# A change to a kernel

A Trainium2 kernel in raw Bass. Each change is traced through the code before it is run; then its result is given, and at the end why.

## The inputs

From the reference program:

~~~python
D_MODEL = 1024
BATCH = 1
SEQ = 512
DEPTH = 1
DEC_BATCH = 8
DEC_SEQ = 8
PAST_LEN = 2048
PAGE_SIZE = 128
R_HEAD_DIM = 64
R_HEADS = D_MODEL // (2 * R_HEAD_DIM)
R_WIDTH = R_HEADS * R_HEAD_DIM
DECAY_LORA = 64
AAA_LORA = 64
GATE_LORA = 128
LNX_EPS = 64e-5
F_HEAD_DIM = 64
F_HEADS = D_MODEL // (2 * F_HEAD_DIM)
F_WIDTH = F_HEADS * F_HEAD_DIM
Q_BLOCK = 128
N_EXPERTS = 64
TOP_K = 6
N_GROUPS = 8
TOPK_GROUPS = 4
EXPERT_FF = 256
SHARED_FF = 256
ROUTED_SCALE = 2.5
NORM_EPS = 1e-6
OFF_R = 0
OFF_K = OFF_R + R_WIDTH
OFF_V = OFF_K + R_WIDTH
OFF_WLO = OFF_V + R_WIDTH
OFF_ALO = OFF_WLO + DECAY_LORA
OFF_GLO = OFF_ALO + AAA_LORA
R_COLS = OFF_GLO + GATE_LORA
OFF_FQ = R_COLS
OFF_FK = OFF_FQ + F_WIDTH
OFF_FV = OFF_FK + F_WIDTH
OFF_FF = OFF_FV + F_WIDTH
OFF_GR = OFF_FF + F_HEADS
OFF_GF = OFF_GR + D_MODEL
IN_COLS = OFF_GF + D_MODEL
kernel_name = 'rwkv7_fox_moe_adaln_step'
F32 = jnp.float32
~~~

The reference program's inputs, by name, type and shape:

~~~text
x_prompt: float32 [1, 512, 1024]
x_sample: float32 [8, 8, 1024]
c_prompt: float32 [1, 1024]
c_sample: float32 [8, 1024]
cache_k: float32 [160, 128, 8, 64]
cache_v: float32 [160, 128, 8, 64]
cache_logf: float32 [160, 128, 8]
page_table: int32 [8, 16]
state_wkv: float32 [8, 8, 64, 64]
state_shift: float32 [8, 1024]
w_ada: float32 [1024, 6144]
b_ada: float32 [6144]
norm1_g: float32 [1024]
w_in: float32 [1024, 5384]
mu_shift: float32 [1792]
w0: float32 [512]
w_w2: float32 [64, 512]
a0: float32 [512]
w_a2: float32 [64, 512]
w_g2: float32 [128, 512]
k_k: float32 [512]
k_a: float32 [512]
r_k: float32 [8, 64]
lnx_w: float32 [512]
lnx_b: float32 [512]
b_f: float32 [8]
w_br_r: float32 [512, 1024]
w_br_f: float32 [512, 1024]
w_out: float32 [1024, 1024]
norm2_g: float32 [1024]
w_router: float32 [1024, 64]
e_bias: float32 [64]
w_exp_gate: float32 [64, 1024, 256]
w_exp_up: float32 [64, 1024, 256]
w_exp_down: float32 [64, 256, 1024]
w_sh_gate: float32 [1024, 256]
w_sh_up: float32 [1024, 256]
w_sh_down: float32 [256, 1024]
normf_g: float32 [1024]
~~~

## The kernel

This version passes the check below. Parts that the changes do not touch are left out, as marked.

~~~python
from contextlib import ExitStack
import numpy as np
import concourse.bass as bass
from concourse import mybir
ALU = mybir.AluOpType
ACT = mybir.ActivationFunctionType
AX = mybir.AxisListType
F32 = mybir.dt.float32
I32 = mybir.dt.int32
U32 = mybir.dt.uint32
D = 1024
DC = D // 128
NP_ = 512
NB = 8
NS = 8
NSM = NB * NS
NT = NP_ + NSM
NTP = NP_ // 128
NTT = NTP + 1
# ... lines 20 to 30 left out
NE = 64
TOPK = 6
EFF = 256
ROUTED_SCALE = 2.5
# ... lines 35 to 41 stand in the diff
       'state_wkv', 'state_shift', 'w_ada', 'b_ada', 'norm1_g', 'w_in', 'mu_shift', 'w0', 'w_w2', 'a0', 'w_a2',
       'w_g2', 'k_k', 'k_a', 'r_k', 'lnx_w', 'lnx_b', 'b_f', 'w_br_r', 'w_br_f', 'w_out', 'norm2_g', 'w_router',
       'e_bias', 'w_exp_gate', 'w_exp_up', 'w_exp_down', 'w_sh_gate', 'w_sh_up', 'w_sh_down', 'normf_g']
OUTS = [('y_prompt', (1, NP_, D)), ('y_sample', (NB, NS, D)), ('k_prompt', (1, NP_, H, HD)),
# ... lines 46 to 50 left out
def build(nc, t, o):
    ctx = ExitStack()
    with ctx:
        ARENA = 53100
        arena = ctx.enter_context(nc.sbuf_tensor("arena", [128, ARENA], F32))
        psum = ctx.enter_context(nc.psum_tensor("psum", [128, 8, 512], F32))
        def view(off, *dims):
            n = int(np.prod(dims))
            assert off + n <= ARENA, (off, dims)
            a = arena[:, off:off + n]
            if len(dims) == 2:
                a = a.rearrange("p (a b) -> p a b", a=dims[0])
            elif len(dims) == 3:
                a = a.rearrange("p (a b c) -> p a b c", a=dims[0], b=dims[1])
            return a
# ... lines 66 to 70 left out
        def sem(name):
            return ctx.enter_context(nc.semaphore(name))
        def scratch(name, shape, dt=F32):
            return nc.dram_tensor(name, shape, dt).ap()
        ident, ones = take(128), take(128)
# ... lines 76 to 89 left out
        ss, rstd = take(8), take(8)
# ... lines 91 to 106 left out
        small0 = at[0]
# ... lines 108 to 162 left out
        x1 = view(QKV0, NTT, D)
        bc2 = view(PM0, 3, 2, D)
        h2 = view(small0 + 2 * 2304, NTT, D)
        h2D = scratch("h2D", (NT, D))
# ... lines 167 to 172 left out
        def route(*dims):
            a = view(rt[0], *dims)
            rt[0] += int(np.prod(dims))
            assert rt[0] <= PM0 + RCH * NT
            return a
        score, biased, masked = route(NTT, NE), route(NTT, NE), route(NTT, NE)
        top8, gtop, gscore, gmask, gpen = route(NTT, 8, 8), route(NTT, 8), route(NTT, 8), route(NTT, 8), route(NTT, 8)
        gidx_u, gidx = route(NTT * 8).bitcast(U32).rearrange("p (a b) -> p a b", a=NTT), route(NTT, 8)
        geq = route(NTT, 8, 4)
        etop, eidx_u, eidx = route(NTT, 8), route(NTT * 8).bitcast(U32).rearrange("p (a b) -> p a b", a=NTT), route(NTT, 8)
        onehot, prod = route(NTT, TOPK, NE), route(NTT, TOPK, NE)
        chosen, rank, over = route(NTT, NE), route(NTT, NE), route(NTT, NE)
# ... lines 185 to 203 stand in the diff
        sile, acte, acteT = [[view(PM0 + 2048 + 256 * (2 * j + k), 256) for k in range(2)] for j in range(3)]
        acteT = [a.rearrange("p (c s) -> p c s", c=2) for a in acteT]
        ykb = [view(ring0 + 6144 * k, TOPK, D) for k in range(2)]
        g2b, nfb = view(small0 + 9728, 2, D), view(small0 + 9728 + 2048, D)
        rho, khat, vT = PM[:, 0:NPAIR], PM[:, NPAIR:2 * NPAIR], PM[:, 2 * NPAIR:3 * NPAIR]
        modD = scratch("modD", (NB + 1, 6 * D))
# ... lines 210 to 230 left out
        sq1, ms1, sqrt1, h_ready = sem("sq1"), sem("ms1"), sem("sqrt1"), sem("h_ready")
        tr1, ev1 = sem("tr1"), sem("ev1")
# ... lines 233 to 258 left out
        sc_out, nw_ps, nw_out = sem("sc_out"), sem("nw_ps"), sem("nw_out")
        vq_mm, ot_ps, yf_out = sem("vq_mm"), sem("ot_ps"), sem("yf_out")
        br_landed, mg_ps, mg_sg, mg_out = sem("br_landed"), sem("mg_ps"), sem("mg_sg"), sem("mg_out")
# ... lines 262 to 267 stand in the diff
        hx_v = sem("hx_v")
        y_a = sem("y_a")
        y_stored, idx_g, idx_s = [sem(f"y_stored{k}") for k in range(2)], sem("idx_g"), sem("idx_s")
# ... lines 271 to 277 stand in the diff
            return 14 * i + 2 * m + g + 1
        def lvp(i, m, g):
            return 12 * i + 2 * (m - 1) + g + 1
# ... lines 281 to 287 left out
        def _(sp):
            def load(dst, src, s):
                sp.dma_start(dst, src).then_inc(s, 16)
            def store(dst, src, s=out_sem):
                sp.dma_start(dst, src).then_inc(s, 16)
            load(cT[:, 0, :], t['c_prompt'].rearrange("b (p c) -> p (b c)", c=DC), c_landed)
            load(cT[:, 1:NB + 1, :], t['c_sample'].rearrange("b (p c) -> p b c", c=DC), c_landed)
            def weights(n):
                kind, j = blocks[n]
# ... lines 297 to 300 left out
                if kind == "ada":
                    src = t['w_ada'].rearrange("(p c) n -> p c n", c=DC)[:, :, 512 * j:512 * j + 512]
                elif kind == "in":
                    a, b = in_cols[j]
                    slot = slot[:, :, 0:b - a]
                    src = t['w_in'].rearrange("(p c) n -> p c n", c=DC)[:, :, a:b]
                elif kind == "gate":
                    src = t['w_in'].rearrange("(p c) n -> p c n", c=DC)[:, :, j:j + 512]
                elif kind == "out":
                    src = t['w_out'].rearrange("(c p) n -> p c n", p=128)[:, :, 512 * j:512 * j + 512]
                elif kind == "shared":
                    slot = slot.rearrange("p c n -> p (c n)")
                    load(slot[:, 0:2048].rearrange("p (c n) -> p c n", c=DC), t['w_sh_gate'].rearrange("(p c) n -> p c n", c=DC), w_landed[n % 3])
                    slot, src = slot[:, 2048:4096].rearrange("p (c n) -> p c n", c=DC), t['w_sh_up'].rearrange("(p c) n -> p c n", c=DC)
                elif kind == "down":
                    slot = slot.rearrange("p c n -> p (c n)")
                    load(slot[:, 2048:2560].rearrange("p (c n) -> p c n", c=DC), t['w_router'].rearrange("(p c) n -> p c n", c=DC), w_landed[n % 3])
                    slot, src = slot[:, 0:2048].rearrange("p (c n) -> p c n", c=2), t['w_sh_down'].rearrange("(p c) n -> p c n", c=2)
# ... lines 319 to 340 left out
            sp.wait_ge(h_ready, NTP)
            store(o['shift_prompt'], x_all[127:128, NTP - 1, :], shift_out)
            sp.wait_ge(h_ready, NTT)
# ... lines 344 to 372 left out
            for p in range(NPAIR):
                for half in range(2):
                    sp.wait_ge(w_out_, 2 + 2 * p + half)
# ... lines 376 to 420 left out
            for k, j in enumerate((2, 3, 4)):
                load(bc2[:, k, 0, :], modD[0:1, j * D:j * D + D].broadcast_to([128, D]), bc_landed)
                for b in range(NB):
                    load(bc2[8 * b:8 * b + 8, k, 1, :],
                         modD[b + 1:b + 2, j * D:j * D + D].broadcast_to([8, D]), bc_landed)
            for n in range(25, 28):
                weights(n)
            for i in range(NTT):
                sp.wait_ge(h_ready, 5 + i + 1)
                store(h2D[128 * i:128 * i + tile_rows(i)], h2[0:tile_rows(i), i, :], mod_stored)
            load(ebias, t['e_bias'].rearrange("(a n) -> a n", a=1).broadcast_to([128, NE]), eb_landed)
# ... lines 432 to 441 stand in the diff
            def load_gate_up(e, u):
                for k, name in enumerate(('w_exp_gate', 'w_exp_up')):
# ... lines 444 to 450 stand in the diff
                e = expert(u, u)
                load_gate_up(e, u)
                load_down(e, u)
            with sp.Fori(0, rest + 2, 2) as i:
# ... lines 455 to 460 left out
            sp.wait_ge(sd_out, 5 + rest + 4)
# ... lines 462 to 465 left out
            for u in range(2):
                sp.wait_ge(y_stored[u], (rest + 4) * 8)
            for i in range(NTT):
# ... lines 469 to 472 left out
                if i >= 1:
                    sp.wait_ge(h_ready, 10 + i)
                    store(o['y_prompt'][0, 128 * (i - 1):128 * i], x1[:, i - 1, :])
            sp.wait_ge(h_ready, 10 + NTT)
# ... lines 477 to 479 left out
        def _(pool):
            params = [(mu_c, 'mu_shift'), (w0c, 'w0'), (a0c, 'a0'), (kkc, 'k_k'), (kac, 'k_a'), (rkc, 'r_k'),
                      (lwc, 'lnx_w'), (lbc, 'lnx_b')]
            for dst, name in params:
                src = t[name] if name != 'r_k' else t[name].rearrange("h d -> (h d)")
                pool.dma_start(dst, src.rearrange("(c p) -> p c", p=128)).then_inc(par_landed, 16)
# ... lines 486 to 488 left out
            def then(ins):
                n[0] += 1
                ins.then_inc(order_pool, 1)
                pool.wait_ge(order_pool, n[0])
# ... lines 493 to 516 left out
            for i in range(NTT):
                T = tile_rows(i)
                for m in range(levels(i)):
                    for g in range(2):
# ... lines 521 to 528 left out
                        pool.tensor_tensor(ML[g][0:T, :, 0:T], AT[0:T, 4 * g:4 * g + 4, 0:T],
                                           level[0:T, m, 0:T].unsqueeze(1).broadcast_to([T, 4, T]), ALU.mult).then_inc(ml_done, 1)
            pool.wait_ge(pg_ids, 16)
            pool.wait_ge(yr_done, NPAIR)
            pool.indirect_dma_start(lf_pages.rearrange("g s h -> g (s h)"), None, t['cache_logf'].rearrange("n s h -> n (s h)"),
                                    bass.IndirectOffsetOnAxis(page_ids, 0)).then_inc(lf_landed, 16)
            pool.wait_ge(h_ready, 5 + NTT)
            then(pool.iota(iota64, [[1, NE]], base=0, channel_multiplier=0, allow_small_or_imprecise_dtypes=True))
            then(pool.iota(iota_p, [[1, 1]], base=0, channel_multiplier=1, allow_small_or_imprecise_dtypes=True))
            then(pool.iota(payload.rearrange("p (i k a) -> p i k a", i=NTT, k=TOPK)[:, :, :, 0:1], [[128, NTT], [0, TOPK], [0, 1]], base=0,
# ... lines 539 to 544 stand in the diff
            pool.memset(fill, NOWHERE).then_inc(pool_route, 1)
            pool.wait_ge(slot_filled, 16)
# ... lines 547 to 555 stand in the diff
            then(pool.memset(hg[1], 0.0))
# ... lines 557 to 586 stand in the diff
            def then(ins):
                n[0] += 1
                ins.then_inc(order_act, 1)
                act.wait_ge(order_act, n[0])
            signalled = {at_ex.name: 32}
            def done(ins, s):
                signalled[s.name] = signalled.get(s.name, 0) + 1
                ins.then_inc(s, 1)
                act.wait_ge(s, signalled[s.name])
# ... lines 596 to 603 left out
            act.activation(rstd, rstd, ACT.Sqrt).then_inc(sqrt1, 1)
            for i in range(NTT + 1):
                T = tile_rows(i) if i < NTT else NB
                for half in range(2):
                    act.wait_ge(tr1, 2 * i + half + 1)
                    src = psum[:, 2 + 2 * (i % 2) + half, 0:4 * T].rearrange("p (c s) -> p c s", c=4)
                    dst = hT[:, 4 * half:4 * half + 4, :]
                    act.activation(dst[:, :, 128 * i:128 * i + T] if i < NTT else dst[:, :, NT:], src, ACT.Copy).then_inc(ev1, 1)
            act.wait_ge(shift_out, 16 * (NB + 1))
            act.wait_ge(dve_const, 1)
            for m in range(RCH + 2 * NPAIR):
                act.wait_ge(pj_ps, m + 1)
                a, b = psum[:, 2 * (m % 3), :], psum[:, 2 * (m % 3) + 1, 0:NCOL - NP_]
                if m < RCH:
# ... lines 618 to 623 left out
                    act.activation(rs[:, :, 0], b[:, NSM:], ACT.Copy).then_inc(pj_out, 1)
                else:
# ... lines 626 to 628 left out
                    act.activation(dst[:, k, NP_:], b[:, 0:NSM], ACT.Copy, scale=scale).then_inc(pj_out, 1)
# ... lines 630 to 640 left out
            for q in range(3 * NPAIR):
                act.wait_ge(lora_ps, q + 1)
                p, k = q // 3, q % 3
                for a, b, bank in ((0, NP_, 2 * (q % 3)), (NP_, NT, 2 * (q % 3) + 1)):
                    src = psum[:, bank, 0:b - a]
# ... lines 646 to 668 left out
            for i in range(NTT):
                T = tile_rows(i)
                for p in range(NPAIR):
                    act.wait_ge(tm_ps, 4 * i + p + 1)
                    act.activation(TM[0:T, p].rearrange("s a b -> s (a b)"), psum[0:T, p % 2, 0:384], ACT.Copy).then_inc(tm_out, 1)
                for m in range(1, levels(i)):
                    for g in range(2):
# ... lines 676 to 678 left out
                        act.activation(TP[g][0:T, :, 0:T], psum[0:T, 4 + g, :].rearrange("s (h t) -> s h t", h=4)[:, :, 0:T],
                                       ACT.Copy).then_inc(p_out, 1)
# ... lines 681 to 696 left out
            for q in range(1 + 2 * NPAIR):
                act.wait_ge(w_ps, q + 1)
                dst = prompt_state if q == 0 else (KK if q % 2 else AA)[0:HD, (q - 1) // 2, 0:512]
                act.activation(dst, psum[0:HD, 6 + q % 2, :], ACT.Copy).then_inc(w_out_, 1)
# ... lines 701 to 708 left out
            for j in range(NTP * H):
# ... lines 710 to 715 left out
                if j >= 1:
# ... lines 717 to 720 left out
                    act.activation(PTb[(j - 1) % 2][:, 0:kw], psum[:, 2 + (j - 1) % 2, 0:kw], ACT.Copy).then_inc(at_pt, 1)
            act.wait_ge(at_tp, NTP * H)
            act.activation(PTb[1], psum[:, 3, :], ACT.Copy).then_inc(at_pt, 1)
            def evacuate_keys(q):
                for j in range(4 * q, 4 * q + 4, 2):
# ... lines 726 to 728 left out
                    act.activation(KTb[0], psum[:, 0, :], ACT.Copy).then_inc(kte[0], 1)
            act.wait_ge(x_ps, H)
            for b in range(NB + 1):
# ... lines 732 to 741 left out
                if b >= 1:
                    for m in range(3):
# ... lines 744 to 747 left out
                        act.activation(PTs[(b - 1) % 2].rearrange("s a b -> s (a b)")[0:r, 512 * m:512 * m + w],
                                       psum[0:r, 5 + (3 * (b - 1) + m) % 2, 0:w], ACT.Copy).then_inc(at_pt, 1)
# ... lines 750 to 772 left out
            act.activation(rstd, rstd, ACT.Sqrt).then_inc(sqrt1, 1)
            for i in range(NTT):
                T = tile_rows(i)
                for half in range(2):
                    act.wait_ge(tr1, 12 + 2 * i + half + 1)
                    src = psum[:, 2 * (i % 2) + half, 0:4 * T].rearrange("p (c s) -> p c s", c=4)
                    act.activation(hT[:, 4 * half:4 * half + 4, 128 * i:128 * i + T], src, ACT.Copy).then_inc(ev1, 1)
            act.wait_ge(pool_route, 1)
            for i in range(NTT):
                T = tile_rows(i)
                act.wait_ge(lg_ps, i + 1)
                act.activation(score[0:T, i, :], psum[0:T, 6 + i % 2, 0:NE], ACT.Sigmoid).then_inc(f_act, 1)
            for i in range(NTT):
                T = tile_rows(i)
                act.wait_ge(sg_ps, i + 1)
                if i >= 2:
                    act.wait_ge(sg_mul, i - 1)
                act.activation(sil_s[i % 2][0:T], psum[0:T, 4 + i % 2, 0:EFF], ACT.Silu).then_inc(sg_act, 1)
                act.wait_ge(sg_tr, i + 1)
                if i >= 2:
                    act.wait_ge(sd_ps, i - 1)
                act.activation(actT_s[i % 2][:, :, 0:T], psum[:, 6, 0:2 * T].rearrange("p (c s) -> p c s", c=2), ACT.Copy).then_inc(sg_at, 1)
            def turned_rows(item, u, first=False):
# ... lines 796 to 817 stand in the diff
            silu(0, 0, True)
            turned_rows(1, 1, True)
            silu(1, 1, True)
# ... lines 821 to 842 left out
            for i in range(NTT):
# ... lines 844 to 847 left out
                act.activation(rstd[0:r, i:i + 1], rstd[0:r, i:i + 1], ACT.Sqrt).then_inc(sqrt1, 1)
        @block.vector
        def _(dve):
            n = [0]
            def then(ins):
                n[0] += 1
                ins.then_inc(order_dve, 1)
                dve.wait_ge(order_dve, n[0])
            signalled = {h_ready.name: NTT, at_oe.name: 16, lf_done.name: 1}
            def done(ins, s):
                signalled[s.name] = signalled.get(s.name, 0) + 1
                ins.then_inc(s, 1)
                dve.wait_ge(s, signalled[s.name])
# ... lines 861 to 900 left out
            dve.tensor_scalar(rstd, ss, 1.0 / D, EPS, ALU.mult, ALU.add).then_inc(ms1, 1)
# ... lines 902 to 904 left out
            for i in range(NTT):
                r, kind = tile_rows(i), i // NTP
                x = x_all[0:r, i, :]
                then(dve.scalar_tensor_tensor(x, x, rstd[0:r, i:i + 1], bcast[0:r, kind, 1, :], ALU.mult, ALU.mult))
                dve.tensor_tensor(x, x, bcast[0:r, kind, 0, :], ALU.add).then_inc(h_ready, 1)
# ... lines 910 to 970 left out
            for i in range(NTT):
                T = tile_rows(i)
# ... lines 973 to 978 left out
                for m in range(levels(i)):
                    for g in range(2):
# ... lines 981 to 988 left out
                        if m < levels(i) - 1:
                            for k in range(2):
                                dst = TIg[g][0:T, 2 * k:2 * k + 2, :, 0:T]
                                src = psum[0:T, (6, 0)[g] + k, :].rearrange("s (h a t) -> s h a t", h=2, a=2)[:, :, :, 0:T]
# ... lines 993 to 1119 left out
            for half in range(2):
                for i in range(NTT):
                    r, kind, q = tile_rows(i), i // NTP, NTT * half + i
                    dve.wait_ge(xo_ps, q + 1)
                    c = slice(512 * half, 512 * half + 512)
                    then(dve.tensor_tensor(xo_tmp[0:r], psum[0:r, q % 4, :], bc2[0:r, 0, kind, c], ALU.mult))
                    done(dve.tensor_tensor(x1[0:r, i, c], x1[0:r, i, c], xo_tmp[0:r], ALU.add), x1_done)
            dve.wait_ge(sq1, 5 + NTT)
            dve.tensor_scalar(rstd, ss, 1.0 / D, EPS, ALU.mult, ALU.add).then_inc(ms1, 1)
            dve.wait_ge(sqrt1, 1 + 1)
# ... lines 1130 to 1137 stand in the diff
                if i >= 2:
                    dve.wait_ge(sg_tr, i - 1)
                dve.tensor_tensor(act_s[i % 2][0:T], sil_s[i % 2][0:T], psum[0:T, 4 + i % 2, EFF:2 * EFF], ALU.mult).then_inc(sg_mul, 1)
# ... lines 1141 to 1145 left out
                dve.tensor_copy(h2[0:T, i, 512:], psum[0:T, 1 + 2 * (i % 2), :]).then_inc(sd_out, 1)
# ... lines 1147 to 1174 left out
            done(dve.tensor_tensor(chosen, chosen, valid[:, 0:NTT].unsqueeze(2).broadcast_to([128, NTT, NE]), ALU.mult), chosen_done)
            then(dve.tensor_tensor(prod, onehot, score.unsqueeze(2).broadcast_to([128, NTT, TOPK, NE]), ALU.mult))
            then(dve.tensor_reduce(wsel, prod, AX.X, ALU.add))
            then(dve.tensor_reduce(wsum[:, 0:NTT], wsel, AX.X, ALU.add))
            then(dve.reciprocal(wsum[:, 0:NTT], wsum[:, 0:NTT]))
            then(dve.tensor_scalar(wsum[:, 0:NTT], wsum[:, 0:NTT], ROUTED_SCALE, None, ALU.mult))
            then(dve.tensor_tensor(wsel, wsel, wsum[:, 0:NTT].unsqueeze(2).broadcast_to([128, NTT, TOPK]), ALU.mult))
# ... lines 1182 to 1224 stand in the diff
            turned_rows(1, 1, True)
            product(1, 1, True)
            turned_rows(2, 0)
# ... lines 1228 to 1243 left out
            for i in range(NTT):
                r, kind = tile_rows(i), i // NTP
# ... lines 1246 to 1255 left out
                dve.tensor_scalar(rstd[0:r, i:i + 1], ss[0:r, i:i + 1], 1.0 / D, EPS, ALU.mult, ALU.add).then_inc(ms1, 1)
                dve.wait_ge(sqrt1, 2 + i + 1)
                then(dve.reciprocal(rstd[0:r, i:i + 1], rstd[0:r, i:i + 1]))
                dve.scalar_tensor_tensor(x, x, rstd[0:r, i:i + 1], nfb[0:r], ALU.mult, ALU.mult).then_inc(h_ready, 1)
        @block.tensor
        def _(pe):
# ... lines 1262 to 1273 left out
            for i in range(NTT + 1):
                T = tile_rows(i) if i < NTT else NB
                if i < NTT:
                    pe.wait_ge(h_ready, i + 1)
                if i >= 2:
                    pe.wait_ge(ev1, 2 * (i - 1))
                for c in range(DC):
                    src = x_all[0:T, i, c::DC] if i < NTT else sstate[:, c::DC]
# ... lines 1282 to 1284 left out
            pe.wait_ge(ev1, 2 * (NTT + 1))
# ... lines 1286 to 1350 left out
            for i in range(NTT):
                T = tile_rows(i)
# ... lines 1353 to 1478 left out
            for q in range(1 + 2 * NPAIR):
# ... lines 1480 to 1483 left out
                for k in range(4):
                    p = (q - 1) // 2
                    b = 4 * ((q - 1) % 2) + k
                    src = Sst[:, k, :] if q == 0 else rho[:, p, 64 * b:64 * b + 64]
# ... lines 1488 to 1552 left out
            def sample_scores(b):
# ... lines 1554 to 1574 left out
                pe.matmul(dst, ident[0:64, 0:64], neg_new[0:64, b, :], start=False, stop=True).then_inc(nw_ps, 1)
# ... lines 1576 to 1639 left out
            for i in range(NTT):
                T = tile_rows(i)
                pe.wait_ge(h_ready, 5 + i + 1)
# ... lines 1643 to 1649 stand in the diff
            w, wd = landed(26).rearrange("p c n -> p (c n)"), landed(27).rearrange("p c n -> p (c n)")
            for i in range(NTT):
                T = tile_rows(i)
                if i >= 2:
                    pe.wait_ge(f_act, 2 + i - 1)
                for c in range(DC):
                    ins = pe.matmul(psum[0:T, 6 + i % 2, 0:NE], hT[:, c, 128 * i:128 * i + T], wd[:, 2048 + NE * c:2048 + NE * c + NE],
# ... lines 1657 to 1659 left out
            for i in range(NTT):
                T = tile_rows(i)
                if i >= 2:
                    pe.wait_ge(sg_mul, i - 1)
# ... lines 1664 to 1668 left out
                pe.wait_ge(sg_mul, i + 1)
                if i >= 1:
                    pe.wait_ge(sg_at, i)
# ... lines 1672 to 1674 left out
                pe.wait_ge(sg_at, i + 1)
                if i >= 2:
                    pe.wait_ge(sd_out, i - 1)
# ... lines 1678 to 1682 left out
            pe.wait_ge(sd_out, NTT)
# ... lines 1684 to 1690 left out
            for i in range(NTT):
                ins = pe.matmul(psum[:, 1, 0:NE], ones, chosen[:, i, :], start=(i == 0), stop=(i == NTT - 1))
            ins.then_inc(rk_ps, 1)
            def turn_rows(item, u, landed, first=False):
                pe.wait_ge(hg_landed[u], landed)
# ... lines 1696 to 1703 stand in the diff
                pe.wait_ge(hx_v, item + 1)
# ... lines 1705 to 1721 stand in the diff
                pe.wait_ge(dn_landed[u], landed)
# ... lines 1723 to 1732 stand in the diff
            turn_rows(0, 0, 16, True)
            gate_up(0, 0, 32, True)
            turn_rows(1, 1, 16)
            gate_up(1, 1, 32, True)
# ... lines 1737 to 1756 left out
    arrays, ins, outs = {}, {}, {}
# ... lines 1758 to 1760 left out
        ins[name] = nc.dram_tensor(f"in_{name}", a.shape, _mybir.dt.from_np(a.dtype), kind="ExternalInput").ap()
# ... lines 1762 to 1766 left out
~~~

## The check

Each version is built for the chip and then run in the instruction-level simulator with its race detector on. The run must end, and the outputs must be finite and agree with the reference within bounds. A version can fail by a data race, a semaphore race, a deadlock, NaN or inf, wrong values, a read of memory that it has not written, or a refusal by the build. The simulator fills memory that was never written with NaN and refuses most reads of bytes that still belong to an earlier tile. The race detector takes semaphore waits and drains, with what follows from them, as order. Queue order serves between TensorE's matmuls and transposes, except in the row-tile case below; on another engine it does not order a compute instruction's write after an earlier compute instruction's read, whatever the distance. It also counts as data races, when nothing orders them, two engines on one PSUM bank and 32-partition quadrant, reads included; two matmuls from different row tiles of one tiling mode into one bank and quadrant; and two Pool instructions in which different Q7 cores both read or both write the same 16 partitions, the cores being counted from each operand's start partition. A wait on an engine's compute instruction covers its earlier compute instructions. Most reads of SBUF or PSUM bytes last written under another tensor's name are refused, padding included.

## Change 1, to the kernel above

~~~diff
--- before.py
+++ after.py
@@ -35,7 +35,7 @@
 EPS = 1e-6
 LNX_EPS = 64e-5
 DECAY_MAX = float(np.exp(-0.5))
-MAXI = NE + (NT * TOPK) // 128 + 3
+NITER = NE // 2 + (NT * TOPK) // 128 + 3
 NOWHERE = 100000
 BIG = 1e30
 INS = ['x_prompt', 'x_sample', 'c_prompt', 'c_sample', 'cache_k', 'cache_v', 'cache_logf', 'page_table',
@@ -185,19 +185,25 @@
         count, ntile, tile_end, tile_start, cmp_i = route(NE), route(NE), route(NE), route(NE), route(NE)
         wsum, valid, iota64, ebias = route(8), route(8), route(NE), route(NE)
         posf = route(NTT, TOPK)
-        item_f, item_i, n_i, iota_p = route(1), route(1).bitcast(I32), route(1).bitcast(I32), route(1)
-        fill = route(2 * MAXI).bitcast(I32)
+        item_f, item_i, n_i, iota_p = route(2), route(2).bitcast(I32), route(1).bitcast(I32), route(1)
+        half_p = route(1)
+        fill = route(3 * NITER).bitcast(I32)
+        key, top_key = route(NE), route(8)
+        wide, inv_width, width_rows = route(NE), route(NE), route(NE)
+        sel2, nt2, end2, start2 = route(2, NE), route(2, NE), route(2, NE), route(2, NE)
         keep = small0 + 3000
         wsel = view(keep, NTT, TOPK)
         pos_i = view(keep + 30, NTT * TOPK).bitcast(I32)
         payload = view(keep + 60, NTT * TOPK * 2).bitcast(I32)
-        slots = view(keep + 120, 2 * MAXI).bitcast(I32)
-        g_idx, s_idx = [view(keep + 320 + 2 * k, 1).bitcast(I32) for k in range(2)], [view(keep + 324 + 2 * k, 1).bitcast(I32) for k in range(2)]
-        slotD = scratch("slotD", (128 * MAXI, 2), I32)
+        slots = [view(keep + 120 + 2 * NITER * k, 2 * NITER).bitcast(I32) for k in range(2)]
+        g_idx, s_idx = [view(keep + 400 + 2 * k, 1).bitcast(I32) for k in range(2)], [view(keep + 404 + 2 * k, 1).bitcast(I32) for k in range(2)]
+        slotD = scratch("slotD", (192 * NITER, 2), I32)
         itemD = scratch("itemD", (1, 136), I32)
         ykD = scratch("ykD", (NT * TOPK, D))
         hg = [view(CONST + 1024 * k, D) for k in range(2)]
         hgT = [view(CONST + 2048 + 1024 * k, DC, 128) for k in range(2)]
+        h2p = view(small0, D)
+        hgT_n = hgT[1].rearrange("p c s -> p (c s)")[:, 0:512].rearrange("p (c s) -> p c s", c=4)
         wgu = [view(ring0 + 6144 * k, 2, DC, EFF) for k in range(2)]
         wdn = [view(ring0 + 6144 * k + 4096, 2, D) for k in range(2)]
         ye = [view(PM0 + 1024 * k, D) for k in range(2)]
@@ -262,6 +268,7 @@
         xo_ps, x1_done = sem("xo_ps"), sem("x1_done")
         sg_ps, sg_act, sg_mul, sg_tr, sg_at, sd_ps, sd_out = sem("sg_ps"), sem("sg_act"), sem("sg_mul"), sem("sg_tr"), sem("sg_at"), sem("sd_ps"), sem("sd_out")
         lg_ps, chosen_done, slots_in, tables, slot_filled = sem("lg_ps"), sem("chosen_done"), sem("slots_in"), sem("tables"), sem("slot_filled")
+        slots_wide = sem("slots_wide")
         eb_landed, slot_set, slots_landed, items_stored, pool_route = sem("eb_landed"), sem("slot_set"), sem("slots_landed"), sem("items_stored"), sem("pool_route")
         hg_landed = [sem(f"hg_landed{k}") for k in range(2)]
         gu_landed, dn_landed = [sem(f"gu_landed{k}") for k in range(2)], [sem(f"dn_landed{k}") for k in range(2)]
@@ -271,7 +278,7 @@
         yk_landed = [sem(f"yk_landed{k}") for k in range(2)]
         def n_items(eng):
             eng.wait_ge(items_stored, 32)
-            return eng.value_load(itemD[0:1, 128:129], min_val=24, max_val=(NT * TOPK + 127 * NE) // 128 - 4)
+            return eng.value_load(itemD[0:1, 128:129], min_val=2 * ((NT * TOPK) // 128) - 4, max_val=2 * (NE // 2 + (NT * TOPK) // 128) - 4)
         def levels(i):
             return 7 if i < NTP else 3
         def lv(i, m, g):
@@ -432,10 +439,12 @@
             sp.wait_ge(pool_route, 1)
             store(slotD.rearrange("(p i) k -> p (i k)", p=128), fill, slot_filled)
             sp.wait_ge(tables, 1)
-            store(itemD[0:1, 0:128].rearrange("a p -> p a"), item_i, items_stored)
+            store(itemD[0:1, 0:128].rearrange("a (j u) -> (a j) u", u=2), item_i[0:64], items_stored)
             store(itemD[0:1, 128:129], n_i[0:1, :], items_stored)
             sp.wait_ge(slot_set, 16 * NTT * TOPK)
-            load(slots, slotD.rearrange("(p i) k -> p (i k)", p=128), slots_landed)
+            load(slots[0], slotD[0:128 * NITER].rearrange("(p i) k -> p (i k)", p=128), slots_landed)
+            for k in range(2):
+                load(slots[1][64 * k:64 * k + 64], slotD[128 * NITER:].rearrange("(p i) k -> p (i k)", p=64), slots_landed)
             def expert(item, u):
                 e = sp.value_load(itemD[0:1, bass.ds(item, 1)], min_val=0, max_val=NE - 1)
                 return e
@@ -444,7 +453,11 @@
                     load(wgu[u][:, k:k + 1].rearrange("p a c n -> p a (c n)"),
                          t[name][bass.ds(e, 1)].rearrange("e (p c) n -> p e (c n)", c=DC), gu_landed[u])
             def load_down(e, u):
-                load(wdn[u].rearrange("p c n -> p (c n)").unsqueeze(1), t['w_exp_down'][bass.ds(e, 1)].rearrange("e (p c) n -> p e (c n)", c=2), dn_landed[u])
+                src = t['w_exp_down'][bass.ds(e, 1)]
+                if u == 0:
+                    load(wdn[0].rearrange("p c n -> p (c n)").unsqueeze(1), src.rearrange("e (p c) n -> p e (c n)", c=2), dn_landed[0])
+                else:
+                    load(wdn[1].unsqueeze(1), src.rearrange("e (c p) n -> p e c n", c=2), dn_landed[1])
             sp.wait_ge(sd_ps, NTT)
             rest = n_items(sp)
             for u in range(2):
@@ -539,6 +552,8 @@
                            channel_multiplier=1))
             then(pool.iota(payload.rearrange("p (i k a) -> p i k a", i=NTT, k=TOPK)[:, :, :, 1:2], [[128 * TOPK, NTT], [1, TOPK], [0, 1]], base=0,
                            channel_multiplier=TOPK))
+            then(pool.memset(half_p[0:64], 0.0))
+            then(pool.memset(half_p[64:128], 1.0))
             then(pool.memset(valid, 1.0))
             then(pool.memset(valid[64:128, NTP:NTP + 1], 0.0))
             then(pool.memset(score.rearrange("p a b -> p (a b)"), 0.5))
@@ -547,9 +562,10 @@
             pool.wait_ge(slots_in, 1)
             for k in range(NTT * TOPK):
                 pool.indirect_dma_start(slotD, bass.IndirectOffsetOnAxis(pos_i[:, k:k + 1], 0), payload[:, 2 * k:2 * k + 2], None,
-                                        bounds_check=128 * MAXI - 1, oob_is_err=False).then_inc(slot_set, 16)
+                                        bounds_check=192 * NITER - 1, oob_is_err=False).then_inc(slot_set, 16)
             rest = n_items(pool)
-            pool.wait_ge(slots_landed, 16)
+            pool.wait_ge(slots_landed, 48)
+            pool.wait_ge(slots_wide, 1)
             pool.wait_ge(sg_ps, NTT)
             pool.wait_ge(lg_ps, NTT)
             then(pool.memset(hg[0], 0.0))
@@ -557,30 +573,42 @@
             def gather(item, u, first=False):
                 if not first:
                     pool.wait_ge(tr1, 22 + item - 1)
-                pool.tensor_copy(g_idx[u], slots[:, bass.ds(item * 2, 1)]).then_inc(idx_g, 1)
+                pool.tensor_copy(g_idx[u], slots[u][:, bass.ds(item - u, 1)]).then_inc(idx_g, 1)
                 pool.wait_ge(idx_g, item + 1)
-                pool.indirect_dma_start(hg[u], None, h2D, bass.IndirectOffsetOnAxis(g_idx[u], 0),
-                                        bounds_check=item + (NT - 1), oob_is_err=False).then_inc(hg_landed[u], 16)
+                if u == 0:
+                    pool.indirect_dma_start(hg[0], None, h2D, bass.IndirectOffsetOnAxis(g_idx[0], 0),
+                                            bounds_check=item + (NT - 1), oob_is_err=False).then_inc(hg_landed[0], 16)
+                else:
+                    pool.indirect_dma_start(hg[1][:, 0:512], None, h2D.rearrange("t (s d) -> (t s) d", s=2), bass.IndirectOffsetOnAxis(g_idx[1], 0),
+                                            bounds_check=item + (2 * NT - 1), oob_is_err=False).then_inc(hg_landed[1], 16)
             def scatter(item, u, stored):
                 if stored is not None:
                     pool.wait_ge(y_stored[u], stored)
-                pool.tensor_copy(s_idx[u], slots[:, bass.ds(item * 2 + 1, 1)]).then_inc(idx_s, 1)
+                pool.tensor_copy(s_idx[u], slots[u][:, bass.ds(item - u + 1, 1)]).then_inc(idx_s, 1)
                 pool.wait_ge(idx_s, item + 1)
                 pool.wait_ge(y_a, item + 1)
                 pool.wait_ge(sd_out, 5 + item + 1)
-                pool.indirect_dma_start(ykD, bass.IndirectOffsetOnAxis(s_idx[u], 0), ye[u], None,
-                                        bounds_check=item + (NT * TOPK - 1), oob_is_err=False).then_inc(y_stored[u], 16)
+                if u == 0:
+                    pool.indirect_dma_start(ykD, bass.IndirectOffsetOnAxis(s_idx[0], 0), ye[0], None,
+                                            bounds_check=item + (NT * TOPK - 1), oob_is_err=False).then_inc(y_stored[0], 16)
+                else:
+                    pool.indirect_dma_start(ykD.rearrange("t (s d) -> (t s) d", s=2), bass.IndirectOffsetOnAxis(s_idx[1], 0), ye[1][:, 0:512], None,
+                                            bounds_check=item + (2 * NT * TOPK - 1), oob_is_err=False).then_inc(y_stored[1], 16)
             gather(0, 0, True)
             gather(1, 1, True)
             gather(2, 0)
+            gather(3, 1)
+            gather(4, 0)
             scatter(0, 0, None)
-            gather(3, 1)
+            gather(5, 1)
             scatter(1, 1, None)
-            with pool.Fori(2, rest + 4, 2) as i:
-                gather(i + 2, 0)
+            with pool.Fori(2, rest + 2, 2) as i:
+                gather(i + 4, 0)
                 scatter(i, 0, i * 8)
-                gather(i + 3, 1)
+                gather(i + 5, 1)
                 scatter(i + 1, 1, i * 8)
+            scatter(rest + 2, 0, (rest + 2) * 8)
+            scatter(rest + 3, 1, (rest + 2) * 8)
         @block.scalar
         def _(act):
             n = [0]
@@ -796,22 +824,28 @@
                 act.wait_ge(tr1, 22 + item + 1)
                 if not first:
                     act.wait_ge(sg_ps, 5 + item - 1)
-                act.activation(hgT[u][:, 0:4, :].rearrange("p c s -> p (c s)"), psum[:, 0, :], ACT.Copy).then_inc(ev1, 1)
+                if u == 0:
+                    act.activation(hgT[0][:, 0:4, :].rearrange("p c s -> p (c s)"), psum[:, 0, :], ACT.Copy).then_inc(ev1, 1)
+                else:
+                    act.activation(hgT_n[:, 0:2, :].rearrange("p c s -> p (c s)"), psum[:, 0, 0:256], ACT.Copy).then_inc(ev1, 1)
             def silu(item, u, first=False):
                 act.wait_ge(sg_ps, 5 + item + 1)
                 if not first:
                     act.wait_ge(sg_mul, 5 + item - 1)
-                act.activation(sile[u], psum[:, 2 + u, 0:EFF], ACT.Silu).then_inc(sg_act, 1)
+                f = EFF if u == 0 else EFF // 2
+                act.activation(sile[u][:, 0:f], psum[:, 2 + u, 0:f], ACT.Silu).then_inc(sg_act, 1)
             def turned_act(item, u, first=False):
                 act.wait_ge(sg_tr, 5 + item + 1)
                 if not first:
                     act.wait_ge(sd_ps, 5 + item - 1)
-                act.activation(acteT[u].rearrange("p c s -> p (c s)"), psum[:, 4, 0:256], ACT.Copy).then_inc(sg_at, 1)
+                n = 256 if u == 0 else 128
+                act.activation(acteT[u].rearrange("p c s -> p (c s)")[:, 0:n], psum[:, 4, 0:n], ACT.Copy).then_inc(sg_at, 1)
             def expert_out(item, u, stored=None):
                 act.wait_ge(sd_ps, 5 + item + 1)
                 if stored is not None:
                     act.wait_ge(y_stored[u], stored)
-                act.activation(ye[u][:, 0:512], psum[:, 5, :], ACT.Copy).then_inc(y_a, 1)
+                n = 128 if u == 0 else 64
+                act.activation(ye[u][0:n, 0:512], psum[0:n, 5, :], ACT.Copy).then_inc(y_a, 1)
             rest = n_items(act)
             act.wait_ge(f_act, 2 + NTT)
             turned_rows(0, 0, True)
@@ -1130,8 +1164,10 @@
             then(dve.reciprocal(rstd, rstd))
             for i in range(NTT):
                 r, kind = tile_rows(i), i // NTP
-                then(dve.scalar_tensor_tensor(h2[0:r, i, :], x1[0:r, i, :], rstd[0:r, i:i + 1], bc2[0:r, 2, kind, :], ALU.mult, ALU.mult))
-                done(dve.tensor_tensor(h2[0:r, i, :], h2[0:r, i, :], bc2[0:r, 1, kind, :], ALU.add), h_ready)
+                then(dve.scalar_tensor_tensor(h2p[0:r], x1[0:r, i, :], rstd[0:r, i:i + 1], bc2[0:r, 2, kind, :], ALU.mult, ALU.mult))
+                done(dve.tensor_tensor(h2[0:r, i, :].rearrange("t (s p c) -> t p s c", s=2, c=4),
+                                       h2p[0:r].rearrange("t (p s c) -> t p s c", s=2, c=4),
+                                       bc2[0:r, 1, kind, :].rearrange("t (p s c) -> t p s c", s=2, c=4), ALU.add), h_ready)
             for i in range(NTT):
                 T = tile_rows(i)
                 dve.wait_ge(sg_act, i + 1)
@@ -1182,43 +1218,71 @@
             dve.wait_ge(rk_ps, 4 + 2)
             then(dve.tensor_copy(count, psum[:, 1, 0:NE]))
             then(dve.tensor_copy(rank, psum[:, 0, 0:NTT * NE].rearrange("p (i e) -> p i e", i=NTT)))
-            then(dve.tensor_scalar(ntile, count, 0.0, None, ALU.is_gt))
+            then(dve.scalar_tensor_tensor(key, count, float(NE), iota64, ALU.mult, ALU.subtract))
+            then(dve.tensor_copy(cmp_i, key))
+            for m in range(NE // 16):
+                then(dve.max(top_key, cmp_i))
+                if m < NE // 16 - 1:
+                    then(dve.match_replace(cmp_i, top_key, cmp_i, -BIG))
+            then(dve.tensor_scalar(sel2[:, 0, :], key, top_key[:, 7:8], None, ALU.is_ge))
+            then(dve.tensor_scalar(sel2[:, 1, :], sel2[:, 0, :], -1.0, 1.0, ALU.mult, ALU.add))
+            then(dve.tensor_scalar(inv_width, sel2[:, 1, :], 1.0 / 128, 1.0 / 128, ALU.mult, ALU.add))
+            then(dve.tensor_scalar(width_rows, sel2[:, 0, :], 64.0 * NITER, 64.0 * NITER, ALU.mult, ALU.add))
+            then(dve.tensor_tensor(wide, count, inv_width, ALU.mult))
+            then(dve.tensor_scalar(ntile, wide, 0.0, None, ALU.is_gt))
             for m in range(1, 5):
-                then(dve.scalar_tensor_tensor(ntile, count, 128.0 * m, ntile, ALU.is_gt, ALU.add))
-            then(dve.tensor_tensor_scan(tile_end, ones[:, 0:NE], ntile, 0.0, ALU.mult, ALU.add))
-            then(dve.tensor_tensor(tile_start, tile_end, ntile, ALU.subtract))
-            then(dve.tensor_scalar(cmp_i, tile_end, iota_p, None, ALU.is_le))
-            then(dve.tensor_reduce(item_f, cmp_i, AX.X, ALU.add))
+                then(dve.scalar_tensor_tensor(ntile, wide, float(m), ntile, ALU.is_gt, ALU.add))
+            then(dve.tensor_tensor(nt2, sel2, ntile.unsqueeze(1).broadcast_to([128, 2, NE]), ALU.mult))
+            for k in range(2):
+                ins = dve.tensor_tensor_scan(end2[:, k, :], ones[:, 0:NE], nt2[:, k, :], 0.0, ALU.mult, ALU.add)
+            then(ins)
+            for k in range(2):
+                then(dve.tensor_scalar(cmp_i, end2[:, k, :], iota_p, None, ALU.is_le))
+                then(dve.tensor_reduce(item_f[:, k:k + 1], cmp_i, AX.X, ALU.add))
             then(dve.tensor_scalar(item_i, item_f, float(NE - 1), None, ALU.min))
-            then(dve.tensor_scalar(cmp_i, iota64, 2.0, tile_end[:, NE - 1:NE], ALU.mult, ALU.is_lt))
-            then(dve.tensor_reduce(item_f, cmp_i, AX.X, ALU.add))
-            done(dve.tensor_scalar(n_i, item_f, -2.0, 2.0, ALU.add, ALU.mult), tables)
-            then(dve.tensor_scalar(over, rank, 128.0, None, ALU.is_ge))
+            then(dve.tensor_tensor(item_f[:, 0:1], end2[:, 0, NE - 1:NE], end2[:, 1, NE - 1:NE], ALU.max))
+            done(dve.tensor_scalar(n_i, item_f[:, 0:1], -2.0, 2.0, ALU.add, ALU.mult), tables)
+            then(dve.tensor_tensor(start2, end2, nt2, ALU.subtract))
+            then(dve.tensor_scalar(start2[:, 1, :], start2[:, 1, :], 128.0 * NITER, None, ALU.add))
+            then(dve.tensor_tensor(start2, start2, sel2, ALU.mult))
+            then(dve.tensor_tensor(tile_start, start2[:, 0, :], start2[:, 1, :], ALU.add))
+            then(dve.tensor_tensor(rank, rank, inv_width.unsqueeze(1).broadcast_to([128, NTT, NE]), ALU.mult))
+            then(dve.tensor_scalar(over, rank, 1.0, None, ALU.is_ge))
             for m in range(2, 5):
-                then(dve.scalar_tensor_tensor(over, rank, 128.0 * m, over, ALU.is_ge, ALU.add))
-            then(dve.scalar_tensor_tensor(rank, over, -128.0, rank, ALU.mult, ALU.add))
+                then(dve.scalar_tensor_tensor(over, rank, float(m), over, ALU.is_ge, ALU.add))
+            then(dve.tensor_tensor(rank, rank, over, ALU.subtract))
             then(dve.tensor_tensor(over, over, tile_start.unsqueeze(1).broadcast_to([128, NTT, NE]), ALU.add))
-            then(dve.scalar_tensor_tensor(rank, rank, float(MAXI), over, ALU.mult, ALU.add))
+            then(dve.tensor_tensor(rank, rank, width_rows.unsqueeze(1).broadcast_to([128, NTT, NE]), ALU.mult))
+            then(dve.tensor_tensor(rank, rank, over, ALU.add))
             then(dve.tensor_tensor(prod, onehot, rank.unsqueeze(2).broadcast_to([128, NTT, TOPK, NE]), ALU.mult))
             then(dve.tensor_reduce(posf, prod, AX.X, ALU.add))
             then(dve.tensor_scalar(valid, valid, -1.0, -float(NOWHERE), ALU.add, ALU.mult))
             done(dve.tensor_tensor(pos_i.rearrange("p (i k) -> p i k", i=NTT), posf,
                                    valid[:, 0:NTT].unsqueeze(2).broadcast_to([128, NTT, TOPK]), ALU.add), slots_in)
+            dve.wait_ge(slots_landed, 48)
+            dve.scalar_tensor_tensor(slots[1], slots[1], 2.0, half_p.broadcast_to([128, 2 * NITER]), ALU.mult, ALU.add).then_inc(slots_wide, 1)
             def turned_rows(item, u, first=False):
                 dve.wait_ge(tr1, 22 + item + 1)
                 if not first:
                     dve.wait_ge(sg_ps, 5 + item - 1)
-                dve.tensor_copy(hgT[u][:, 4:8, :].rearrange("p c s -> p (c s)"), psum[:, 1, :]).then_inc(hx_v, 1)
+                if u == 0:
+                    dve.tensor_copy(hgT[0][:, 4:8, :].rearrange("p c s -> p (c s)"), psum[:, 1, :]).then_inc(hx_v, 1)
+                else:
+                    dve.tensor_copy(hgT_n[:, 2:4, :].rearrange("p c s -> p (c s)"), psum[:, 1, 0:256]).then_inc(hx_v, 1)
             def product(item, u, first=False):
                 dve.wait_ge(sg_act, 5 + item + 1)
                 if not first:
                     dve.wait_ge(sg_tr, 5 + item - 1)
-                dve.tensor_tensor(acte[u], sile[u], psum[:, 2 + u, EFF:2 * EFF], ALU.mult).then_inc(sg_mul, 1)
+                f = EFF if u == 0 else EFF // 2
+                dve.tensor_tensor(acte[u][:, 0:f], sile[u][:, 0:f], psum[:, 2 + u, f:2 * f], ALU.mult).then_inc(sg_mul, 1)
             def expert_out(item, u, stored=None):
                 dve.wait_ge(sd_ps, 5 + item + 1)
                 if stored is not None:
                     dve.wait_ge(y_stored[u], stored)
-                dve.tensor_copy(ye[u][:, 512:], psum[:, 6, :]).then_inc(sd_out, 1)
+                if u == 0:
+                    dve.tensor_copy(ye[0][:, 512:], psum[:, 6, :]).then_inc(sd_out, 1)
+                else:
+                    dve.tensor_copy(ye[1][64:128, 0:512], psum[64:128, 6, :]).then_inc(sd_out, 1)
             rest = n_items(dve)
             turned_rows(0, 0, True)
             product(0, 0, True)
@@ -1643,7 +1707,7 @@
                 if i >= 2:
                     pe.wait_ge(ev1, 12 + 2 * (i - 1))
                 for c in range(DC):
-                    ins = pe.transpose(psum[:, 2 * (i % 2) + c // 4, T * (c % 4):T * (c % 4) + T], h2[0:T, i, c::DC], ident[0:T, 0:T])
+                    ins = pe.transpose(psum[:, 2 * (i % 2) + c // 4, T * (c % 4):T * (c % 4) + T], h2[0:T, i, 512 * (c // 4) + c % 4:512 * (c // 4) + 512:4], ident[0:T, 0:T])
                     if c % 4 == 3:
                         ins.then_inc(tr1, 1)
             pe.wait_ge(ev1, 12 + 2 * NTT)
@@ -1696,8 +1760,12 @@
                 if not first:
                     pe.wait_ge(ev1, 22 + item)
                     pe.wait_ge(hx_v, item)
-                for c in range(DC):
-                    ins = pe.transpose(psum[:, c // 4, 128 * (c % 4):128 * (c % 4) + 128], hg[u][:, c::DC], ident)
+                if u == 0:
+                    for c in range(DC):
+                        ins = pe.transpose(psum[:, c // 4, 128 * (c % 4):128 * (c % 4) + 128], hg[0][:, 512 * (c // 4) + c % 4:512 * (c // 4) + 512:4], ident)
+                else:
+                    for c in range(4):
+                        ins = pe.transpose(psum[:, c // 2, 128 * (c % 2):128 * (c % 2) + 128], hg[1][:, c:512:4], ident)
                 ins.then_inc(tr1, 1)
             def gate_up(item, u, landed, first=False):
                 pe.wait_ge(ev1, 22 + item + 1)
@@ -1705,17 +1773,27 @@
                 pe.wait_ge(gu_landed[u], landed)
                 if not first:
                     pe.wait_ge(sg_mul, 5 + item - 1)
-                for k in range(2):
+                if u == 0:
+                    for k in range(2):
+                        for c in range(DC):
+                            ins = pe.matmul(psum[:, 2, EFF * k:EFF * k + EFF], hgT[0][:, c, :], wgu[0][:, k, c, :],
+                                            start=(c == 0), stop=(c == DC - 1))
+                else:
                     for c in range(DC):
-                        ins = pe.matmul(psum[:, 2 + u, EFF * k:EFF * k + EFF], hgT[u][:, c, :], wgu[u][:, k, c, :],
-                                        start=(c == 0), stop=(c == DC - 1))
+                        for g in range(2):
+                            ins = pe.matmul(psum[64 * g:64 * g + 64, 3, 0:EFF].rearrange("s (k f) -> s k f", k=2),
+                                            hgT_n[:, c % 4, 64 * (c // 4):64 * (c // 4) + 64], wgu[1][:, :, c, 128 * g:128 * g + 128],
+                                            start=(c == 0), stop=(c == DC - 1))
                 ins.then_inc(sg_ps, 1)
             def turn_act(item, u, first=False):
                 pe.wait_ge(sg_mul, 5 + item + 1)
                 if not first:
                     pe.wait_ge(sg_at, 5 + item)
-                for c in range(2):
-                    ins = pe.transpose(psum[:, 4, 128 * c:128 * c + 128], acte[u][:, c::2], ident)
+                if u == 0:
+                    for c in range(2):
+                        ins = pe.transpose(psum[:, 4, 128 * c:128 * c + 128], acte[0][:, c::2], ident)
+                else:
+                    ins = pe.transpose(psum[:, 4, 0:128], acte[1][:, 0:128], ident)
                 ins.then_inc(sg_tr, 1)
             def down(item, u, landed, first=False):
                 pe.wait_ge(sg_at, 5 + item + 1)
@@ -1723,10 +1801,17 @@
                 if not first:
                     pe.wait_ge(y_a, item)
                     pe.wait_ge(sd_out, 5 + item)
-                for half in range(2):
+                if u == 0:
+                    for half in range(2):
+                        for c in range(2):
+                            ins = pe.matmul(psum[:, 5 + half, :], acteT[0][:, c, :], wdn[0][:, c, 512 * half:512 * half + 512],
+                                            start=(c == 0), stop=(c == 1))
+                else:
+                    act_n = acteT[1].rearrange("p c s -> p (c s)")
                     for c in range(2):
-                        ins = pe.matmul(psum[:, 5 + half, :], acteT[u][:, c, :], wdn[u][:, c, 512 * half:512 * half + 512],
-                                        start=(c == 0), stop=(c == 1))
+                        for g in range(2):
+                            ins = pe.matmul(psum[64 * g:64 * g + 64, 5 + g, :], act_n[:, 64 * c:64 * c + 64], wdn[1][:, c, 512 * g:512 * g + 512],
+                                            start=(c == 0), stop=(c == 1))
                 ins.then_inc(sd_ps, 1)
             rest = n_items(pe)
             pe.wait_ge(slots_in, 1)
~~~

### Trace

1. Hunks, in order.
   - Constants: `MAXI` becomes `NITER`.
   - Buffers: `item_f`, `item_i` and `fill` are resized. `half_p`, `key`, `top_key`, `wide`, `inv_width`, `width_rows`, `sel2`, `nt2`, `end2`, `start2` are new. `slots` becomes two views, `slotD` has `192 * NITER` rows, and `h2p` and `hgT_n` are new.
   - Semaphore `slots_wide` is new, and the `n_items` bounds change.
   - SP: item table as pairs, three loads of slots, a new layout for `wdn[1]`.
   - Pool: `half_p` memsets, bounds, half-row gather and scatter, gathers issued further ahead, peeled scatters.
   - ACT: narrower evacuations for u=1.
   - DVE: permuted h2, top-32 selection, new positions, rescaled `slots[1]`.
   - PE: new transpose strides, u=1 matmuls on 64-partition halves of banks 3, 5 and 6.

2. Numbers. NT = 512 + 64 = 520, and NT * TOPK = 3120, with 3120 // 128 = 24. The old MAXI is 64 + 24 + 3 = 91. The new NITER is 32 + 24 + 3 = 59. `slotD` therefore has shape (192 * 59, 2) = (11328, 2).

3. Does the unchanged store still fit the new `slotD`? The line is `store(slotD.rearrange("(p i) k -> p (i k)", p=128), fill, slot_filled)`. Before, slotD had 128 * 91 rows, so i = 91 and the row was 182 words, equal to `fill = route(2 * MAXI)`. Now i must be 11328 / 128 = 88.5. Since 128 * 88 = 11264, 64 rows are left over, and the split `(p i)` with p=128 has no integer i. `fill = route(3 * NITER)` is 177 words per partition, and 128 * 177 = 22656 = 11328 * 2. The word total agrees, but 177 is odd while each slotD row is a pair, so `(i k)` with k = 2 cannot be 177. If i were floored to 88, the `slotD` side would be [128, 176] against fill's [128, 177], and the shapes of the DMA would disagree. Either reading stops while the program is being built. The line is in plain Python inside `build`, reached on every trace, so no schedule avoids it.

4. Do the other slotD views divide? `slotD[0:128 * NITER]` with p=128 gives i = 59, row 118. `slotD[128 * NITER:]` has 3776 rows, and p=64 gives 59, row 118. Both match `2 * NITER`. Only the fill view is odd.

5. Route space. Old words: 960 + 320 + 160 + 80 + 160 + 120 + 3840 + 960 + 320 + 144 + 30 + 4 + 182 = 7280. New words: 7094 + 6 + 1 + 177 + 72 + 192 + 512 = 8054, a growth of 774 (3096 bytes per partition). The assert is `rt[0] <= PM0 + RCH * NT`. The start of `rt` and the value of `RCH` are in lines left out. If RCH is 14 (1792 / 128), the limit is PM0 + 7280, and a start at PM0 would overrun by 774 words. This cannot be settled from the printed lines, but it would be a build stop as well.

6. Keep area: slots occupy keep+120..238 and keep+238..356, with indices at 400 to 407. keep+407 is small0+3407, below h2 at small0+4608. `h2p` is small0..+1024. Each iteration's write and read of `h2p` is closed by `then` and `done`.

7. Permutation: h2 at 512s + 4p + c holds the original 8p + 4s + c. The transpose slice `512 * (c // 4) + c % 4:512 * (c // 4) + 512:4` takes 128 elements, giving partition p the row 8p + c, as `w_exp_gate` wants. Half row s of h2D holds chunks 4s to 4s+3, and `hgT_n[:, c % 4, 64 * (c // 4):...]` selects exactly that.

8. PE for u=1: the two groups in bank 3 write partitions 0-63 and 64-127. By the Trainium skill's page on PSUM, first_mm clears bits only over the quadrants written, so these interleaved groups keep their sums. `wdn[1]` as `(c p)` matches `act_n[:, 64 * c:64 * c + 64]`. Banks 5 and 6 hand output halves 0 and 1 to partitions 0-63 and 64-127 of `ye[1]`, matching 2 * row + `half_p`.

9. Counts: if 32 experts are in use, the wide list has at least 32 tiles; otherwise it has at least 25. So the minimum of 24 holds. Each list has at most 56 tiles, so rest is at most 108. The last gather, item rest+5 = 113 with u=1, starts at column 112 of 118. Scatter `stored` is 8 * rest + 16 at the end, and SP waits (rest + 4) * 8, which agrees. Gather 4 needs the transpose of item 2, and gather 5 that of item 3. The PE and ACT loop bodies are partly left out, but nothing printed makes those two depend on scatters 0 or 1, since the first `expert_out` waits use `stored=None`.

10. Selection: key = 64 * count - index is distinct and at most 33280, so exact. Four rounds of `dve.max` with three replacements leave the 32nd key in `top_key[:, 7:8]`. Positions use powers of two, so r/128 * 128 * 59 is exact. `slots_wide` follows the wait for 48 on `slots_landed`, and `half_p` is finished before `pool_route`, which SP waits for.

11. Weighing: data flow, PSUM use and semaphore counts hold as far as printed. The fill store is certain: 11328 rows do not split over 128 partitions, and 177 words cannot be pairs. It is met while the program is built, before any simulation. The route assert in step 5 may stop the build even earlier, with the same letter. The forecast is a refusal by the build.

Verdict before the run: the build refuses it (chance of passing: 3 in 100).

### Result

The version passed the check. It also gave the right result on a Trainium2 chip.

## Why change 1 passed

A near version deadlocked:

~~~text
DeadlockException: Deadlock detected!
simulate(): machine quiescent with 15 timeline(s) still parked — deadlock:
  The program has branches, so an instruction said to be still to come may never run.
  Core 0: PL is stuck at I-14981 (FusedRegOps, just before kernel.py:576): tr1 (Sem120) is 87 and must be >= 88. Everything found on this core that adds to i
~~~

From that version to this one:

~~~diff
--- before.py
+++ after.py
@@ -603,9 +603,11 @@
             gather(5, 1)
             scatter(1, 1, None)
-            with pool.Fori(2, rest + 4, 2) as i:
+            with pool.Fori(2, rest + 2, 2) as i:
                 gather(i + 4, 0)
                 scatter(i, 0, i * 8)
                 gather(i + 5, 1)
                 scatter(i + 1, 1, i * 8)
+            scatter(rest + 2, 0, (rest + 2) * 8)
+            scatter(rest + 3, 1, (rest + 2) * 8)
         @block.scalar
         def _(act):
~~~

The easiest break is the end of Pool's loop, because gathers now run four items ahead of scatters. Each gather waits `pool.wait_ge(tr1, 22 + item - 1)`, so PE must have turned item - 2.

With `pool.Fori(2, rest + 2, 2)` the last trip has i = rest. Its last gather is item rest + 5, which needs tr1 at rest + 26. The last two scatters are peeled off without gathers.

The near version runs one more trip, i = rest + 2. Its gathers are items rest + 6 and rest + 7, needing rest + 27 and rest + 28. The message has tr1 at 87 and wants 88. `n_i` is always even, so the second gather is the stuck one and rest is 60: item 67, waiting for item 65 to be turned. A tr1 of 87 means 65 items turned, 0 to 64. PE's loop is not printed, so that it ends there is inferred from the message.

Pool is in order, so `scatter(i + 1, 1, i * 8)` behind the wait never issues. SP's `pool.wait_ge`-like counterpart, `sp.wait_ge(y_stored[u], (rest + 4) * 8)`, cannot be met for u = 1. The passing version needs at most 86 and still makes 32 scatters per side, 32 * 16 = 512 = 64 * 8. The rule comes from the code and the message: a wait may not exceed what its producer ever adds.

The trace in hindsight. Step 2 is false: "NT = 512 + 64 = 520". The sum is 576, so NT * TOPK = 3456, the quotient is 27, MAXI was 94 and NITER is 62. Step 3's refusal falls with it: 192 * 62 = 11904 = 128 * 93, and `fill` has 186 words = 93 pairs. Redoing the addition would have shown this.

Step 5's second fault is absent too. Route words go from 7286 to 8063, and with RCH at 14 the limit is PM0 + 8064: a start at PM0 fits by one word.

In step 4 the row is 124 words. In step 6 slots end at keep+368. In step 9 the minimum is 50, not 24 (27 tiles suffice), the maximum is 114, and the last gather then reads column 118 of 124. In step 10 the largest key is 36864 and the factor is 62.

Step 9 checked the last gather's column and the stored counts, but not its `tr1` wait against the items turned.

To carry over. Recompute every derived constant before building a divisibility fault on it. When a change lets a loop prefetch further ahead, take the last trip's prefetch wait and compare it with the producer's final count, then check that the peeled tail still makes every remaining store.
